# Attention stage: output matmuls issued four steps at a time, with a six-slot ring for the transposed probabilities

A Trainium2 kernel in raw Bass, reviewed for correctness before it was run.

## The reference

~~~python
import math
import jax, jax.numpy as jnp
from jax import lax
import numpy as np
D_MODEL = 1024
BATCH = 1
SEQ = 2048
DEPTH = 1
SSM_HEADS = 16
SSM_HEAD_DIM = 64
SSM_INNER = SSM_HEADS * SSM_HEAD_DIM
SSM_GROUPS = 4
SSM_HEADS_PER_GROUP = SSM_HEADS // SSM_GROUPS
SSM_STATE = 128
SSM_CONV = 4
SSM_CHUNK = 128
SSM_CONV_DIM = SSM_INNER + 2 * SSM_GROUPS * SSM_STATE
ATTN_HEAD_DIM = 64
ATTN_SLOTS = 8
ATTN_PATTERNS = ((128, 1), (512, 4), (2048, 16))
ATTN_GROUPS = len(ATTN_PATTERNS)
ATTN_Q_WIDTH = ATTN_GROUPS * ATTN_SLOTS * ATTN_HEAD_DIM
ATTN_KV_WIDTH = ATTN_SLOTS * ATTN_HEAD_DIM
ATTN_BLOCK = 128
SC_WIDTH = 512
SC_CONV = 3
N_BRANCH = 3
NORM_EPS = 1e-6
SPLITS = (
    SSM_INNER,
    SSM_CONV_DIM,
    SSM_HEADS,
    ATTN_Q_WIDTH,
    ATTN_KV_WIDTH,
    ATTN_KV_WIDTH,
    ATTN_KV_WIDTH,
    SC_WIDTH,
    SC_WIDTH,
    SC_WIDTH,
    SC_WIDTH,
    N_BRANCH * D_MODEL,
)
IN_WIDTH = sum(SPLITS)
SPLIT_OFFSETS = tuple(int(o) for o in np.cumsum(SPLITS)[:-1])
kernel_name = "hybrid_ssd_dilated_attn_shortconv"
def rms_norm(x, w):
    xf = x.astype(jnp.float32)
    y = xf * lax.rsqrt(jnp.mean(xf * xf, axis=-1, keepdims=True) + NORM_EPS)
    return (y * w.astype(jnp.float32)).astype(x.dtype)
def causal_depthwise_conv(x, w):
    k_width = w.shape[0]
    return lax.conv_general_dilated(
        x, w[:, None, :].astype(x.dtype), window_strides=(1,),
        padding=((k_width - 1, 0),), dimension_numbers=("NWC", "WIO", "NWC"),
        feature_group_count=x.shape[-1])
def ssd_scan(xdt, a, b_in, c_in):
    bsz, s = xdt.shape[:2]
    n_chunks = s // SSM_CHUNK
    def chunks(t):
        return jnp.moveaxis(t.reshape(bsz, n_chunks, SSM_CHUNK, *t.shape[2:]), 1, 0)
    causal = jnp.tril(jnp.ones((SSM_CHUNK, SSM_CHUNK), dtype=bool))[None, :, :, None, None]
    def step(state, inp):
        xc, ac, bc, cc = inp
        cs = jnp.cumsum(ac, axis=1)
        seg = cs[:, :, None] - cs[:, None, :]
        lmat = jnp.exp(jnp.where(causal, seg, -jnp.inf))
        cb = jnp.einsum("blgn,bsgn->blsg", cc, bc)
        y_diag = jnp.einsum("blsg,blsgj,bsgjp->blgjp", cb, lmat, xc)
        y_off = jnp.einsum("blgn,bgjpn,blgj->blgjp", cc, state, jnp.exp(cs))
        decay = jnp.exp(cs[:, -1:] - cs)
        new_state = (state * jnp.exp(cs[:, -1])[..., None, None]
                     + jnp.einsum("blgn,blgj,blgjp->bgjpn", bc, decay, xc))
        return new_state, y_diag + y_off
    state0 = jnp.zeros((bsz, SSM_GROUPS, SSM_HEADS_PER_GROUP, SSM_HEAD_DIM, SSM_STATE), jnp.float32)
    _, ys = lax.scan(step, state0, (chunks(xdt), chunks(a), chunks(b_in), chunks(c_in)))
    return jnp.moveaxis(ys, 0, 1).reshape(xdt.shape)
def ssd_branch(z, xbc, dt_raw, conv_w, conv_b, dt_bias, a_log, d_skip, norm_w):
    bsz, s, _ = xbc.shape
    xbc = jax.nn.silu(causal_depthwise_conv(xbc, conv_w) + conv_b.astype(xbc.dtype))
    gn = SSM_GROUPS * SSM_STATE
    xs = xbc[..., :SSM_INNER].astype(jnp.float32).reshape(
        bsz, s, SSM_GROUPS, SSM_HEADS_PER_GROUP, SSM_HEAD_DIM)
    b_in = xbc[..., SSM_INNER:SSM_INNER + gn].astype(jnp.float32).reshape(bsz, s, SSM_GROUPS, SSM_STATE)
    c_in = xbc[..., SSM_INNER + gn:].astype(jnp.float32).reshape(bsz, s, SSM_GROUPS, SSM_STATE)
    dt = jax.nn.softplus(dt_raw.astype(jnp.float32) + dt_bias.astype(jnp.float32))
    dt = dt.reshape(bsz, s, SSM_GROUPS, SSM_HEADS_PER_GROUP)
    a_neg = -jnp.exp(a_log.astype(jnp.float32)).reshape(SSM_GROUPS, SSM_HEADS_PER_GROUP)
    y = ssd_scan(xs * dt[..., None], dt * a_neg, b_in, c_in)
    y = y + xs * d_skip.astype(jnp.float32).reshape(SSM_GROUPS, SSM_HEADS_PER_GROUP, 1)
    yg = y.reshape(bsz, s, SSM_INNER) * jax.nn.silu(z.astype(jnp.float32))
    yg = yg.reshape(bsz, s, SSM_GROUPS, SSM_INNER // SSM_GROUPS)
    yg = yg * lax.rsqrt(jnp.mean(yg * yg, axis=-1, keepdims=True) + NORM_EPS)
    yg = yg.reshape(bsz, s, SSM_INNER) * norm_w.astype(jnp.float32)
    return yg.astype(z.dtype)
def dilated_window_attention(q, k, v, window, dilation):
    bsz, s, h, dh = q.shape
    n_back = window // dilation
    length = s // dilation
    n_blocks = -(-length // ATTN_BLOCK)
    padded = n_blocks * ATTN_BLOCK
    def residues(t):
        return t.reshape(bsz, length, dilation, h, dh).transpose(0, 2, 1, 3, 4)
    qr = jnp.pad(residues(q), ((0, 0), (0, 0), (0, padded - length), (0, 0), (0, 0)))
    qb = qr.reshape(bsz, dilation, n_blocks, ATTN_BLOCK, h, dh)
    def key_blocks(t):
        tr = jnp.pad(residues(t), ((0, 0), (0, 0), (ATTN_BLOCK, padded - length), (0, 0), (0, 0)))
        tr = tr.reshape(bsz, dilation, n_blocks + 1, ATTN_BLOCK, h, dh)
        return jnp.concatenate([tr[:, :, :-1], tr[:, :, 1:]], axis=3)
    kb = key_blocks(k)
    vb = key_blocks(v)
    q_idx = jnp.arange(ATTN_BLOCK)[:, None] + ATTN_BLOCK
    k_idx = jnp.arange(2 * ATTN_BLOCK)[None, :]
    diff = q_idx - k_idx
    band = (diff >= 0) & (diff <= n_back)
    key_pos = jnp.arange(n_blocks)[:, None] * ATTN_BLOCK - ATTN_BLOCK + k_idx
    valid = band[None] & (key_pos >= 0)[:, None, :]
    scores = jnp.einsum("brnqhd,brnkhd->brnhqk", qb, kb) * (ATTN_HEAD_DIM ** -0.5)
    scores = jnp.where(valid[None, None, :, None], scores, -jnp.inf)
    m = jnp.max(scores, axis=-1, keepdims=True)
    p = jnp.exp(scores - m)
    den = jnp.sum(p, axis=-1)
    o = jnp.einsum("brnhqk,brnkhd->brnqhd", p, vb) / jnp.moveaxis(den, -1, -2)[..., None]
    lse = jnp.moveaxis(m[..., 0] + jnp.log(den), -1, -2)
    o = o.reshape(bsz, dilation, padded, h, dh)[:, :, :length]
    o = o.transpose(0, 2, 1, 3, 4).reshape(bsz, s, h, dh)
    lse = lse.reshape(bsz, dilation, padded, h)[:, :, :length]
    lse = lse.transpose(0, 2, 1, 3).reshape(bsz, s, h)
    return o, lse
def attention_branch(q, k, v):
    bsz, s, _ = q.shape
    qf = q.astype(jnp.float32).reshape(bsz, s, ATTN_GROUPS, ATTN_SLOTS, ATTN_HEAD_DIM)
    kf = k.astype(jnp.float32).reshape(bsz, s, ATTN_SLOTS, ATTN_HEAD_DIM)
    vf = v.astype(jnp.float32).reshape(bsz, s, ATTN_SLOTS, ATTN_HEAD_DIM)
    outs, lses = [], []
    for g, (window, dilation) in enumerate(ATTN_PATTERNS):
        o, lse = dilated_window_attention(qf[:, :, g], kf, vf, window, dilation)
        outs.append(o)
        lses.append(lse)
    weights = jax.nn.softmax(jnp.stack(lses, axis=0), axis=0)
    out = jnp.sum(weights[..., None] * jnp.stack(outs, axis=0), axis=0)
    return out.reshape(bsz, s, ATTN_KV_WIDTH).astype(q.dtype)
def hybrid_layer(x, norm_pre, norm_post, w_in, ssm_conv_w, ssm_conv_b, dt_bias, a_log,
                 d_skip, ssm_norm, sc_conv_w, p_ssm, p_attn, p_sc, w_out):
    bsz, s, _ = x.shape
    h = rms_norm(x, norm_pre)
    proj = h @ w_in.astype(h.dtype)
    (z, xbc, dt_raw, q, k, v, g_attn, u, b_sc, c_sc, g_sc, merge) = jnp.split(
        proj, SPLIT_OFFSETS, axis=-1)
    y_ssm = ssd_branch(z, xbc, dt_raw, ssm_conv_w, ssm_conv_b, dt_bias, a_log, d_skip, ssm_norm)
    y_attn = attention_branch(q, k, v) * jax.nn.silu(g_attn)
    y_sc = b_sc * causal_depthwise_conv(c_sc * u, sc_conv_w) * jax.nn.silu(g_sc)
    gates = jax.nn.sigmoid(merge.astype(jnp.float32)).reshape(bsz, s, N_BRANCH, D_MODEL)
    merged = (gates[:, :, 0] * (y_ssm @ p_ssm.astype(y_ssm.dtype)).astype(jnp.float32)
              + gates[:, :, 1] * (y_attn @ p_attn.astype(y_attn.dtype)).astype(jnp.float32)
              + gates[:, :, 2] * (y_sc @ p_sc.astype(y_sc.dtype)).astype(jnp.float32))
    out = merged.astype(x.dtype) @ w_out.astype(x.dtype)
    return x + rms_norm(out, norm_post)
def setup_inputs(seed: int = 0) -> dict:
    key = jax.random.key(seed)
    ks = jax.random.split(key, 16)
    def nrm(k, shape, scale):
        return jax.random.normal(k, shape, jnp.float32) * scale
    x = nrm(ks[0], (BATCH, SEQ, D_MODEL), 1.0)
    norm_pre = 1.0 + nrm(ks[1], (DEPTH, D_MODEL), 0.05)
    norm_post = 1.0 + nrm(ks[2], (DEPTH, D_MODEL), 0.05)
    w_in = nrm(ks[3], (DEPTH, D_MODEL, IN_WIDTH), D_MODEL ** -0.5)
    ssm_conv_w = nrm(ks[4], (DEPTH, SSM_CONV, SSM_CONV_DIM), SSM_CONV ** -0.5)
    ssm_conv_b = nrm(ks[5], (DEPTH, SSM_CONV_DIM), 0.01)
    dt0 = jnp.exp(jax.random.uniform(ks[6], (DEPTH, SSM_HEADS), jnp.float32,
                                     math.log(1e-3), math.log(1e-1)))
    dt_bias = dt0 + jnp.log(-jnp.expm1(-dt0))
    a_log = jnp.log(jax.random.uniform(ks[7], (DEPTH, SSM_HEADS), jnp.float32, 1.0, 16.0))
    d_skip = 1.0 + nrm(ks[8], (DEPTH, SSM_HEADS), 0.05)
    ssm_norm = 1.0 + nrm(ks[9], (DEPTH, SSM_INNER), 0.05)
    sc_conv_w = nrm(ks[10], (DEPTH, SC_CONV, SC_WIDTH), SC_CONV ** -0.5)
    p_ssm = nrm(ks[11], (DEPTH, SSM_INNER, D_MODEL), SSM_INNER ** -0.5)
    p_attn = nrm(ks[12], (DEPTH, ATTN_KV_WIDTH, D_MODEL), ATTN_KV_WIDTH ** -0.5)
    p_sc = nrm(ks[13], (DEPTH, SC_WIDTH, D_MODEL), SC_WIDTH ** -0.5)
    w_out = nrm(ks[14], (DEPTH, D_MODEL, D_MODEL), D_MODEL ** -0.5)
    return {"x": x, "norm_pre": norm_pre, "norm_post": norm_post, "w_in": w_in,
            "ssm_conv_w": ssm_conv_w, "ssm_conv_b": ssm_conv_b, "dt_bias": dt_bias,
            "a_log": a_log, "d_skip": d_skip, "ssm_norm": ssm_norm, "sc_conv_w": sc_conv_w,
            "p_ssm": p_ssm, "p_attn": p_attn, "p_sc": p_sc, "w_out": w_out}
def reference(x, norm_pre, norm_post, w_in, ssm_conv_w, ssm_conv_b, dt_bias, a_log,
              d_skip, ssm_norm, sc_conv_w, p_ssm, p_attn, p_sc, w_out):
    for i in range(DEPTH):
        x = hybrid_layer(x, norm_pre[i], norm_post[i], w_in[i], ssm_conv_w[i], ssm_conv_b[i],
                         dt_bias[i], a_log[i], d_skip[i], ssm_norm[i], sc_conv_w[i],
                         p_ssm[i], p_attn[i], p_sc[i], w_out[i])
    return x
_drawn_inputs = setup_inputs
def setup_inputs(seed=0):
    import zlib
    import numpy as np
    out = dict(_drawn_inputs(seed))
    spreads = {}
    factors = {'ssm_conv_b': 6.037, 'd_skip': 9.164}
    for name, (base, spread) in spreads.items():
        noise = np.random.default_rng([zlib.crc32(name.encode()), seed]).standard_normal(out[name].shape)
        drawn = base * np.exp(spread * noise) if base else spread * noise
        out[name] = __import__('jax').numpy.asarray(drawn.astype(out[name].dtype))
    for name, factor in factors.items():
        out[name] = (out[name] * factor).astype(out[name].dtype)
    return out
~~~

## The kernel before

This version passed the check below.

Parts that the change does not touch are left out, as marked.

~~~python
import itertools
from contextlib import ExitStack
import concourse.bass as bass
from concourse import mybir
F32 = mybir.dt.float32
F32R = mybir.dt.float32r
ALU = mybir.AluOpType
ACT = mybir.ActivationFunctionType
P = 128
SEQ, DM = 2048, 1024
KC = DM // P
TILES = SEQ // P
BANK = 512
SPANS = SEQ // BANK
HEADS, HDIM, GROUPS, STATE = 16, 64, 4, 128
SSM = HEADS * HDIM
HALF = SEQ // 2
GW = SSM // GROUPS
SLOTS, PATTERNS = 8, ((128, 1), (512, 4), (2048, 16))
KV = SLOTS * HDIM
PAIR = 2 * HDIM
OUT_W = HDIM + 1
SC = 512
EPS = 1e-6
RUNS = 4
NEG = -1e30
C_Z = 0
C_XBC = C_Z + SSM
C_DT = C_XBC + SSM + 2 * GROUPS * STATE
C_Q = C_DT + HEADS
C_G = C_Q + 3 * KV + 2 * KV
C_U = C_G + KV
C_B, C_C, C_GSC = C_U + SC, C_U + 2 * SC, C_U + 3 * SC
C_MERGE = C_U + 4 * SC
IN_W = C_MERGE + 3 * DM
class Scope:
# ... lines 37 to 39 left out
    def sb(self, name, shape, dt=F32):
        return self.stack.enter_context(self.nc.sbuf_tensor(name, shape, dt))
    def ps(self, name, shape, dt=F32):
        return self.stack.enter_context(self.nc.psum_tensor(name, shape, dt))
    def sem(self, name):
        return self.stack.enter_context(self.nc.semaphore(name))
    def cleared_sem(self, name):
        self.cleared.append(self.nc.alloc_semaphore(name=name))
# ... lines 48 to 57 left out
def transpose_by_columns(pe, out, of, ident):
    for at in (slice(0, P // 2), slice(P // 2, P)):
        last = pe.transpose(out[at], of[:, at], ident, tile_position=(0, at.start))
    return last
def wait_alone(eng, sem, value, carrier):
    eng.wait_ge(sem, value)
    eng.sem_inc(carrier, 1)
PRODUCTS = SUMS = 7
FIRST_HALF = (("gates", 12), ("kv", 4), ("g", 2), ("q", 6), ("xbc", 8), ("sc", 8), ("z", 4))
SECOND_HALF = (("z", 4), ("q", 6), ("xbc", 8), ("sc", 8), ("g", 2), ("kv", 4))
SETS = [(kind, i, half) for half, kinds in enumerate((FIRST_HALF, SECOND_HALF)) for kind, n in kinds for i in range(n)]
NSETS = len(SETS)
TURN = sum(n for _, n in FIRST_HALF)
B11, B21, B12, B22 = range(4)
PAD = 4
# ... lines 73 to 102 left out
def projection_stage(nc, w, d, kept, wt, v, v_all, ident, eps, spare, keep):
    BPREP, TSTEP, DT, CHAIN = 1, 9, (41, 44), 46
    with ExitStack() as stack:
# ... lines 106 to 171 left out
        def weight(u, k):
# ... lines 173 to 175 left out
            return raw[u % 2 * 2 + which[1]][:, which[2] * 4:which[2] * 4 + 4].rearrange("p c n -> p (c n)")
        def wait_stage(eng, u, slot):
            n = stores_before(u, slot)
            if n:
                eng.wait_ge(stored[slot], 16 * n)
        def out_block(u, m, n):
            at = slice(n * BANK, (n + 1) * BANK)
# ... lines 183 to 190 left out
        with nc.Block() as block:
# ... lines 192 to 608 left out
            def _(dve):
# ... lines 610 to 709 left out
                for u in range(NSETS):
# ... lines 711 to 787 left out
                    if u - 1 in DT:
# ... lines 789 to 798 left out
                        if half:
                            dve.wait_ge(dt_made, 4)
                            stt(t1, t0, -1.0, t0, ALU.mult, ALU.max).then_inc(chain_dve, 1)
                    if u == CHAIN:
                        dve.wait_ge(chain_act, 3)
# ... lines 804 to 814 left out
                        dve.wait_ge(chain_dve, 7)
                        stt(v["dt"], t0, 0.0, t3, ALU.max, ALU.add).then_inc(step, 1)
                        dve.wait_ge(step, next(steps))
                        stt(v["a"].rearrange("p (c h) -> p c h", h=HEADS), v["dt"].rearrange("p (c h) -> p c h", h=HEADS), -1.0,
# ... lines 819 to 847 left out
def ssd_gates_stage(nc, w, d, h, wt, v, ident, eps, spare, keep, first):
    PAIRS, UNITS, ITEMS = TILES // 2, 3 * DM // P, 6
# ... lines 850 to 1171 left out
                        dve.wait_ge(skip_added, c + 1)
                        dve.wait_ge(z_transposed, c + 1)
                        tt(yg[:], ps_x[:], y[:], ALU.mult).then_inc(gated, 1)
                        dve.wait_ge(sdec_ready, c + 1)
                        dve.wait_ge(update_made, c + 2)
                        tt(state[:], ps_m[:], sdec[:], ALU.add).then_inc(state_made, 1)
                        dve.wait_ge(std_made, c + 1)
                        dve.reciprocal(rstd[:], std[:]).then_inc(rstd_made, 1)
                        dve.wait_ge(rstd_made, c + 1)
                        for g in range(GROUPS):
                            at = slice(g * GW, (g + 1) * GW)
                            last = stt(yn[:, at], yg[:, at], rstd[:, g:g + 1], norm_b[:, at], ALU.mult, ALU.mult)
                        last.then_inc(yn_made, 1)
def load_first_block(sp, w, d, raw, y_lo, loaded, part):
    if part < 2:
        for c in range(4 * part, 4 * part + 4):
            sp.dma_start(y_lo[c].bitcast(F32), d["y_ssm"][c, :, :HALF]).then_inc(loaded, 16)
        return
    for p, at, n in (("p_ssm", 0, 8), ("p_sc", 8, 4)):
        sp.dma_start(raw[:, at:at + n], w[p][0, :, :P].rearrange("(c p) n -> p c n", p=P)).then_inc(loaded, 16)
def load_weights_of(sp, w, raw, m, branches, loaded):
    for br in branches:
        _, p, at, n = BRANCHES[br]
        sp.dma_start(raw[:, at:at + n], w[p][0, :, m * P:(m + 1) * P].rearrange("(c p) n -> p c n", p=P)
                     ).then_inc(loaded[at > 0], 16)
def first_sc(work, c):
    return work[:].rearrange("p k t -> p (k t)")[:, c * HALF:(c + 1) * HALF]
FIRST_Y, FIRST_W, W_AHEAD, W_SPLIT = 4, 12, 5, 3
N_ATT, N_GT = 2 * 3 * (SLOTS // 2) * (PAIR + 4), KV // P * 2 * P
def first_y_hi(spare, c):
    return spare[:, c * HALF:(c + 1) * HALF]
def attention_stage(nc, w, d, ident, raw, y_lo, work, spare, first, split, att_all, handed, att_stored):
    NB, PAIRS = TILES, SLOTS // 2
    dil = [x[1] for x in PATTERNS]
    blocks = [[(r, n) for r in range(x) for n in range(SEQ // x // P)] for x in dil]
    steps = [(g, sl, b) for sl in range(2) for g in range(3) for b in range(0, NB, 2)]
    NS, NV = len(steps), 12
    SPAN = NB // 2
    ALL = NS * PAIRS
    FIRST = NV // 3
    stores = [1, dil[1], 1]
    v_at = {at + n + NS * i: (i + (g == 0), g, n) for i in range(PAIRS) for g, at in ((1, 0), (2, SPAN), (0, 4 * SPAN + 4))
            for n in range(NV // 3) if i + (g == 0) < PAIRS}
    turns = [("v", 0, 0, n) for n in range(FIRST)]
    for j in range(ALL + 2):
        turns += ([("v", *v_at[j])] if j in v_at else []) + ([("p", j - 2)] if j >= 2 else [])
    turn_of = {x: n for n, x in enumerate(turns)}
    v_turns = [x for x in turns if x[0] == "v"]
    with ExitStack() as stack:
        s = Scope(nc, stack)
        q_s = [spare[:, :SEQ], spare[:, SEQ:], s.sb("a_q", [P, SEQ], F32R)[:]]
        v_t, k_raw = work[:, 0], work[:, 1]
        v_runs = s.sb("a_vruns", [P, SEQ])
        k_hi, k_lo = split
        next_w_hi, next_w_lo = (x[:, 0].rearrange("p (c n) -> p c n", n=P)[:, :FIRST_W] for x in split)
        v_tok = s.sb("a_vt", [P, 3, NB, 2 * OUT_W])
        band, band_runs = s.sb("a_band", [P, 2, P]), s.sb("a_bandruns", [P, 2, P])
        zero = s.sb("a_zero", [P, 2, P])
        scores = s.sb("a_scores", [P, 4, 2, 2 * P])
        probs = s.sb("a_probs", [P, 4, 2, 2 * P])
        probs_t = s.sb("a_probst", [P, 4, 4, P])
        y_at = {ALL - SPAN * 2 + 2 + 4 * (c % 2) + SPAN * (c // 2): c for c in range(FIRST_Y)}
        att_rest = att_all[:].rearrange("p (g b q) -> p g b q", g=2, b=NB)
        att = [s.sb("a_att", [P, NB, PAIR + 4])[:], att_rest[:, 0], att_rest[:, 1]]
        ps_s = s.ps("a_pss", [P, 2, 2, 2 * P])
        ps_t = s.ps("a_pst", [P, 4, 4, P])
        ps_o = s.ps("a_pso", [P, 2, 4, P])
        q_loaded = [first["q0"], first["q1"], s.sem("a_q2_loaded")]
        next_loaded = s.sem("a_next_loaded")
        k_loaded, v_loaded, band_turn = first["k"], first["v"], s.sem("a_band_turn")
        v_ordered = s.sem("a_v_ordered")
        k_hi_made, v_turned, ones_made = (s.sem(n) for n in ("a_khi_r", "a_vT", "a_ones_r"))
        k_made = s.sem("a_k_made")
        s_made = s.sem("a_s_made")
        masked = s.sem("a_masked")
        exped = s.sem("a_exped")
        p_turned = s.sem("a_pT")
        t_taken = s.sems("a_t_taken", 2)
        o_made = s.sem("a_o_made")
        o_taken = s.sem("a_o_taken")
        stored = att_stored
        def width(g, b):
            return (1 if blocks[g][b][1] == 0 else 2) * P
        def strided(ap, g):
            return ap.rearrange("p (m r) -> p r m", r=dil[g])
        def keys_of(ap, g, r, first, n):
            if g == 0:
                return ap[:, first:first + n]
            blocks_at = slice(first * dil[g] // P, (first + n) * dil[g] // P)
            if g == 1:
                return ap.rearrange("p (b r i) -> p r b i", r=RUNS, i=P // RUNS)[:, r, blocks_at]
            return ap.rearrange("p (b r j s) -> p r s b j", r=RUNS, s=dil[2] // RUNS, j=P // dil[2])[
                :, r % RUNS, r // RUNS, blocks_at]
        def residues(ap, g):
            return ap.rearrange("p (r m) -> p r m", r=dil[g])
        def evacuate(eng, parity, copy, j):
            eng.wait_ge(p_turned, j + 5)
            eng.wait_ge(o_made, j + 1)
            n = turn_of["p", j]
            g, sl, b = steps[j % NS]
            if width(g, b) == width(g, b + 1) == 2 * P:
                copy(probs_t[:, j % 4], ps_t[:, n % 4]).then_inc(t_taken[parity], 1)
            elif width(g, b + 1) == P:
                copy(probs_t[:, j % 4, 1::2], ps_t[:, n % 4, 1::2]).then_inc(t_taken[parity], 1)
            else:
                copy(probs_t[:, j % 4, 1:], ps_t[:, n % 4, 1:]).then_inc(t_taken[parity], 1)
        def evacuate_v(eng, parity, copy, which):
            pair, g, quarter = which
            if pair:
                eng.wait_ge(o_made, NS * (pair - (g == 0)) + {0: 4 * SPAN + 4, 1: 1, 2: 4}[g])
            eng.wait_ge(v_turned, v_turns.index(("v", *which)) + 1)
            copy(v_tok[:, g, quarter * 4:quarter * 4 + 4].rearrange("p b (s q) -> p b s q", q=OUT_W)[:, :, :, :HDIM],
                 ps_t[:, turn_of["v", *which] % 4].rearrange("p b (s q) -> p b s q", q=HDIM)).then_inc(t_taken[parity], 1)
        def scored(unit, g):
            return NS // 2 * unit + SPAN * (g + 1) + NS // 2
        def quarter(n):
            return slice(n * SEQ // FIRST, (n + 1) * SEQ // FIRST)
        def split_hi(act, unit, sl):
            act.wait_ge(k_loaded, 32 * unit + 32)
            act.wait_ge(s_made, NS + NS // 2 * (unit - 1))
            act.activation(k_hi[:, sl], k_raw, ACT.Copy).then_inc(k_hi_made, 1)
        def split_first_hi(act, n):
            if n == 0:
                act.wait_ge(k_loaded, 32)
            act.activation(k_hi[:, 0, quarter(n)], k_raw[:, quarter(n)], ACT.Copy).then_inc(k_hi_made, 1)
        def split_first_lo(pool, n):
            pool.wait_ge(k_hi_made, n + 1)
            pool.tensor_tensor(k_lo[:, 0, quarter(n)], k_raw[:, quarter(n)], k_hi[:, 0, quarter(n)].bitcast(F32), ALU.subtract
                               ).then_inc(k_made, 1)
        def split_lo(pool, unit, sl):
            pool.wait_ge(k_hi_made, unit + FIRST)
            pool.tensor_tensor(k_lo[:, sl], k_raw, k_hi[:, sl].bitcast(F32), ALU.subtract).then_inc(k_made, 1)
        def order_values(pool, pair):
            pool.wait_ge(v_loaded, 16 * pair + 16)
            if pair:
                pool.wait_ge(v_turned, NV * pair)
                pool.wait_ge(v_ordered, FIRST * pair)
            for n in range(FIRST):
                at = slice(n * SEQ // FIRST, (n + 1) * SEQ // FIRST)
                pool.tensor_copy(runs(v_runs[:, at]), by_runs(v_t[:, at])).then_inc(v_ordered, 1)
        with nc.Block() as block:
            @block.sync
            def _(sp):
                def load_k(pair, sl, unit):
                    sp.wait_ge(k_made, unit + FIRST)
                    load_keys(sp, d, k_raw, pair, sl, k_loaded)
                def load_q(pair, sl, unit, g):
                    sp.wait_ge(s_made, scored(unit, g))
                    sp.dma_start(q_s[g].bitcast(F32), d["qs"][4 * g + pair, sl]).then_inc(q_loaded[g], 16)
                def store(i, g):
                    sp.wait_ge(o_taken, 24 * i + 12 + 4 * g + 6)
                    to = d["att"][g, :, i:i + 1]
                    for r in range(stores[g]):
                        if g == 1:
                            n = NB // dil[1]
                            sp.dma_start(to.rearrange("(n p r) o q -> r p n (o q)", p=P, r=dil[1])[r],
                                         att[g][:, r * n:(r + 1) * n]
                                         ).then_inc(stored[g], 16)
                        else:
                            order = "(n p) o q -> p n (o q)" if g == 0 else "(p n) o q -> p n (o q)"
                            sp.dma_start(to.rearrange(order, p=P), att[g]
                                         ).then_inc(stored[g], 16)
                def load_ahead():
                    sp.wait_ge(v_turned, NV * PAIRS)
                    sp.wait_ge(v_ordered, FIRST * PAIRS)
                    sp.wait_ge(k_made, 2 * PAIRS + FIRST)
# ... lines 1338 to 1363 left out
            def _(pool):
                pool.sem_inc(k_made, 1)
                pool.memset(v_tok[:].rearrange("p g b (s q) -> p (g b s) q", q=OUT_W)[:, :, HDIM:], 1.0
                            ).then_inc(ones_made, 1)
                pool.memset(zero[:], 0.0).then_inc(band_turn, 1)
# ... lines 1369 to 1392 left out
            def _(pe):
                pe.sem_inc(s_made, NS)
                pe.sem_inc(p_turned, 4)
                pe.sem_inc(o_made, 4)
                pe.wait_ge(ones_made, 1)
                def turn_values(which):
                    pair, g, quarter = which
                    n = turn_of["v", *which]
                    if g == 0:
                        pe.wait_ge(v_ordered, FIRST * pair + quarter + 1)
                    elif quarter == 0:
                        pe.wait_ge(v_loaded, 16 * pair + 16)
                    pe.wait_ge(t_taken[n % 2], n // 2 + 1)
                    for b in range(4):
                        r, m = blocks[g][quarter * 4 + b]
                        of = v_t if g else v_runs[:]
                        last = pe.transpose(ps_t[:, n % 4, b], strided(of, g)[:, r, m * P:(m + 1) * P], ident[:])
                    last.then_inc(v_turned, 1)
                def score(j):
                    g, sl, b = steps[j % NS]
                    unit = 2 * (j // NS) + sl
                    if b == 0:
                        pe.wait_ge(q_loaded[g], 16 * unit + 16)
                        if g == 0 and unit:
                            pe.wait_ge(k_made, unit + FIRST + 1)
                    if unit == 0 and g == 0:
                        pe.wait_ge(k_made, 2 + (b + 1) * FIRST // NB)
                    pe.wait_ge(masked, j + 1)
                    bank = ps_s[:, j % 2].rearrange("p e k -> p (e k)")
                    for e in range(2):
                        at = (b + e) * P
                        r, m = blocks[g][b + e]
                        n = width(g, b + e)
                        for k, first in ((k_hi, True), (k_lo, False)):
                            keys = keys_of(k[:, sl], g, r, (m + 1) * P - n, n)
                            last = pe.matmul(bank[:, (e + 1) * 2 * P - n:(e + 1) * 2 * P], q_s[g][:, at:at + P], keys,
                                             start=first, stop=not first)
                    last.then_inc(s_made, 1)
                def turn(j):
                    g, sl, b = steps[j % NS]
                    n = turn_of["p", j]
                    pe.wait_ge(exped, j + 5)
                    pe.wait_ge(t_taken[n % 2], n // 2 + 1)
                    for e in range(2):
                        for h in range(2 - width(g, b + e) // P, 2):
                            last = pe.transpose(ps_t[:, n % 4, 2 * e + h], probs[:, j % 4, e, h * P:(h + 1) * P],
                                                ident[:])
                    last.then_inc(p_turned, 1)
                def output(j):
                    g, sl, b = steps[j % NS]
                    n = turn_of["p", j]
                    if sl == 0 and b == 0:
                        for quarter in (2, 3):
                            v = turn_of["v", j // NS, g, quarter]
                            pe.wait_ge(t_taken[v % 2], v // 2 + 3)
                    pe.wait_ge(t_taken[n % 2], n // 2 + 3)
                    if j % 2 == 0:
                        pe.wait_ge(o_taken, j // 2 + 1)
                    for e in range(2):
                        first = 2 - width(g, b + e) // P
                        for h in range(first, 2):
                            last = matmul_by_columns(pe, ps_o[:, j // 2 % 2, (b + e) % 4, :OUT_W], probs_t[:, j % 4, 2 * e + h],
                                                     v_tok[:, g, b + e - 1 + h, sl * OUT_W:(sl + 1) * OUT_W],
                                                     start=h == first, stop=h == 1)
                    last.then_inc(o_made, 1)
                for n in range(FIRST):
                    turn_values((0, 0, n))
                for j in range(ALL + 4):
                    if j < ALL:
                        score(j)
                    if j in v_at:
                        turn_values(v_at[j])
                    if 2 <= j < ALL + 2:
                        turn(j - 2)
                    if j >= 4 and j % 2:
                        output(j - 5)
                        output(j - 4)
            @block.scalar
            def _(act):
                act.sem_inc(exped, 4)
                act.sem_inc(t_taken[1], 2)
                copy = lambda to, of: act.activation(to, of, ACT.Copy)
                for n in range(FIRST):
                    split_first_hi(act, n)
                    if n % 2:
                        evacuate_v(act, 1, copy, (0, 0, n))
                for j in range(ALL + 2):
                    if j < ALL:
                        g, sl, b = steps[j % NS]
                        act.wait_ge(masked, j + 3)
                        act.wait_ge(p_turned, j + 1)
                        for e in range(2):
                            n = width(g, b + e)
                            last = act.activation(probs[:, j % 4, e, 2 * P - n:], scores[:, j % 4, e, 2 * P - n:],
                                                  ACT.Exp, bias=att[g][:, b + e, 2 * OUT_W + sl:2 * OUT_W + sl + 1],
                                                  scale=-1.0)
                        last.then_inc(exped, 1)
                        unit = j // (NS // 2) + 1
                        if j % (NS // 2) == SPAN + 2 and unit < 2 * PAIRS:
                            split_hi(act, unit, unit % 2)
                    if j == ALL - 20:
                        act.wait_ge(next_loaded, 160)
                        act.wait_ge(s_made, NS + NS // 2 * (2 * PAIRS - 1))
                        copy(next_w_hi, raw[:, :FIRST_W]).then_inc(handed["w_hi"], 1)
                    if j in y_at:
                        c = y_at[j]
                        act.wait_ge(s_made, scored(2 * PAIRS, c * HALF // SEQ))
                        copy(first_y_hi(spare, c), y_lo[c].bitcast(F32)).then_inc(handed["y_hi"], 1)
                    if j in v_at and turn_of["v", *v_at[j]] % 2:
                        evacuate_v(act, 1, copy, v_at[j])
                    if j >= 2 and turn_of["p", j - 2] % 2:
                        evacuate(act, 1, copy, j - 2)
            @block.vector
            def _(dve):
                dve.sem_inc(masked, 2)
                dve.sem_inc(t_taken[0], 2)
                dve.sem_inc(o_taken, 2)
                for g in range(3):
                    dve.sem_inc(stored[g], 16 * stores[g])
                flat = lambda ap: ap.rearrange("p a k -> p (a k)")
                bands = [flat(band_runs[:]), flat(band[:]), flat(band[:])]
                order_values(dve, 0)
                dve.wait_ge(band_turn, 5)
                for n in range(0, FIRST, 2):
                    evacuate_v(dve, 0, dve.tensor_copy, (0, 0, n))
                for j in range(ALL + 5):
                    if j < ALL:
                        g, sl, b = steps[j % NS]
                        if j % SPAN == 0:
                            dve.wait_ge(stored[g], 16 * stores[g] * (j // NS + 1))
                        dve.wait_ge(exped, j + 1)
                        dve.wait_ge(s_made, j + 1 + NS)
                        for e in range(2):
                            n = width(g, b + e)
                            last = dve.tensor_tensor_reduce(
                                out=scores[:, j % 4, e, 2 * P - n:], in0=ps_s[:, j % 2, e, 2 * P - n:],
                                in1=bands[g][:, 2 * P - n:], scale=-HDIM ** -0.5, scalar=-NEG, op0=ALU.add, op1=ALU.min,
                                accum_out=att[g][:, b + e, 2 * OUT_W + sl:2 * OUT_W + sl + 1])
                        last.then_inc(masked, 1)
                    if j in v_at and turn_of["v", *v_at[j]] % 2 == 0:
                        evacuate_v(dve, 0, dve.tensor_copy, v_at[j])
                    if 2 <= j < ALL + 2 and turn_of["p", j - 2] % 2 == 0:
                        evacuate(dve, 0, dve.tensor_copy, j - 2)
                    if j >= 6 and j % 2 == 0:
                        grp = j // 2 - 3
                        g, sl, b = steps[2 * grp % NS]
                        dve.wait_ge(o_made, 2 * grp + 6)
                        dve.tensor_copy(att[g][:, b:b + 4, sl * OUT_W:(sl + 1) * OUT_W], ps_o[:, grp % 2, :, :OUT_W]
                                        ).then_inc(o_taken, 1)
FIRST_SC = 8
BRANCHES = [("y_ssm", "p_ssm", 0, 8), ("y_sc", "p_sc", 8, 4), ("y_attn", "p_attn", 12, 4)]
def merge_branches_stage(nc, w, d, ident, raw, y_lo_of_ssd, work, spare, split_keys, att_all, total_odd, acc,
                         handed, att_stored, stored, out_ahead, parts):
    NM, UNITS, LATE, FULL, SECOND, SSM_N = DM // P, 20, 4, 8, 12, 8
    with ExitStack() as stack:
        s = Scope(nc, stack)
        y_hi_of_rest, y_lo_of_rest = s.sb("b_yhi", [P, 12, HALF], F32R), s.sb("b_ylo", [P, 8, HALF], F32R)
        y_hi = [first_y_hi(spare, c) for c in range(FIRST_Y)] + [y_hi_of_rest[:, c] for c in range(12)]
        w_hi, w_lo = (x[:].rearrange("p k (c n) -> p k c n", n=P) for x in split_keys)
        att = att_all[:, :N_ATT].rearrange("p (t g a q) -> p t g a q", t=2, g=3, q=PAIR + 4)
        g_t = att_all[:, N_ATT:N_ATT + N_GT].rearrange("p (q t) -> p q t", t=2 * P)
        flat = work[:].rearrange("p k t -> p (k t)")
        gate = flat[:, :3 * HALF].rearrange("p (b t) -> p b t", b=3)
        total = [flat[:, 3 * HALF:], total_odd[:]]
        top = s.sb("b_top", [P, 2, SLOTS])
        low = s.sb("b_low", [P, 2, 3, SLOTS])
        ex = s.sb("b_ex", [P, 2, 3, SLOTS])
        den = s.sb("b_den", [P, 2, SLOTS])
        ps = s.ps("b_ps", [P, KV // P, 2 * P])
        y_lo = y_lo_of_ssd + [y_lo_of_rest[:, c] for c in range(8)]
        y_raw = [lo.bitcast(F32) for lo in y_lo]
        sc_raw = {FIRST_SC + c: first_sc(work, c) for c in range(4)}
        ow_hi, ow_raw, m_raw, m_hi, m_lo = output_buffers(raw, work, spare, split_keys, att_all)
        att_loaded, g_loaded, low_made, ex_made, step, ex_scaled, part_made, part2_made, o_half, o_made, ya_hi_made = (
            s.sem("b_" + n) for n in ("att_loaded", "g_loaded", "low_r", "ex_r", "step", "exs_r", "part_r", "part2_r",
                                      "ohalf_r", "o_r", "yahi_r"))
        y_loaded = s.sems("b_y_loaded", 8)
        gate_loaded, gate_made, acc_made = (s.sems("b_" + n, 3) for n in ("gate_loaded", "gate_r", "acc_r"))
        partial_loaded, raw_loaded = s.sems("b_partial_loaded", 2), handed["raw_loaded"]
        w_hi_made, w_made, y_hi_made, y0_made = (handed[n] for n in ("w_hi", "w", "y_hi", "y0"))
        y1_made, share_made = s.sem("b_y1_r"), s.sem("b_share_r")
        w_first_hi, w_first_made = s.sem("b_wfirst_hi"), s.sem("b_wfirst_r")
        turned = s.sem("b_turned")
        gated = s.sem("b_gated")
        ya_made = s.sem("b_ya_r")
        y_stored = s.sem("b_y_stored")
        summed = s.sem("b_summed")
        acc_taken = s.sems("b_acc_taken", 3)
        late_loaded = s.sems("b_late_loaded", 4)
        o1_half, o1_made = s.sem("b_o1half_r"), s.sem("b_o1_r")
        def halves(t, g):
            return att[:, t, g, :, :2 * OUT_W].rearrange("p a (s q) -> p a s q", q=OUT_W)[:, :, :, :HDIM]
        def whole(t):
            return att[:, t, 1, :, :PAIR].rearrange("p a (s q) -> p a s q", q=HDIM)
        def share(t, g):
            return ex[:, t, g].rearrange("p (a s) -> p a s", s=2).unsqueeze(3).to_broadcast([P, SLOTS // 2, 2, HDIM])
        def chunks_of(u):
            return slice(0, 12) if u < LATE else slice(12, 16) if u < FULL else slice(0, 16)
        def raw_of(u, at):
            turn = 4 * (u - LATE + 1) % 16 if LATE <= u < FULL else 0
            return raw[:, turn - 4:turn] if turn else raw[:, at]
        def lanes(u, k):
            return [(0, 0), (1, 1)] if u < LATE else [(k, 2)] if u < FULL else [(0, 0), (1, 1), (2, 2)]
        def raw_count(u, part):
            return 16 * u if u < LATE else 16 * (u - 4) if part == 0 else 32 * u - 176
        def whole_unit(u):
            return u if u < LATE else u - 4
        with nc.Block() as block:
            @block.sync
            def _(sp):
# ... lines 1603 to 1622 left out
                def load_att(pair):
                    if pair:
                        sp.wait_ge(o_made, pair)
                        sp.wait_ge(o1_made, pair)
                    for g in (0, 2, 1):
# ... lines 1628 to 1632 left out
                def load_late(u):
                    k = u % 2
                    sp.wait_ge(summed, max(u, LATE + 1))
                    load_gate(k, 2, u - LATE, 0)
                    sp.wait_ge(stored[k], 16 * (u // 2) + 16)
# ... lines 1638 to 1641 left out
                for u in range(SECOND):
# ... lines 1643 to 1650 left out
                    for lane, br in lanes(u, k) if merging else ():
                        if u == 0:
                            sp.wait_ge(y0_made, FIRST_SC + lane + 1)
                        sp.wait_ge(summed, u + 1 if u < LATE else max(9, 2 * u - (7 if lane == 2 else 8)))
                        load_gate(lane, br, m, 0)
                    if merging:
# ... lines 1657 to 1714 left out
            def _(pool):
# ... lines 1716 to 1728 left out
                def weigh(pair):
# ... lines 1730 to 1735 left out
                    pool.wait_ge(part2_made, pair + 1)
                    tt(whole(0), window(0), window(2), ALU.add).then_inc(o_made, 1)
                for u in range(SECOND):
                    split(u + 1, (u + 1) % 2, chunks_of(u + 1))
# ... lines 1740 to 1751 left out
            def _(act):
# ... lines 1753 to 1755 left out
                act.sem_inc(w_first_hi, 1)
                copy = lambda to, of: act.activation(to, of, ACT.Copy)
                def hi_of_y(chunks):
                    for c in chunks:
                        act.wait_ge(y_loaded[c // 2], 32)
                        copy(y_hi[c], y_raw[c]).then_inc(y_hi_made, 1)
                def split(u, k, at, raw_at):
                    if isinstance(u, int) and LATE <= u < FULL:
# ... lines 1764 to 1773 left out
                    if at.start == 0:
                        first = slice(0, SSM_N)
                        copy(w_hi[:, k, first], raw[:, first]).then_inc(w_first_hi, 1)
                        act.wait_ge(raw_loaded[1], raw_at[1])
                        at = slice(SSM_N, at.stop)
                    copy(w_hi[:, k, at], raw_of(u if at.start == 12 else 0, at)).then_inc(w_hi_made, 1)
                def shares_of_windows(pair):
                    act.wait_ge(low_made, pair + 1)
                    act.activation(ex[:], low[:], ACT.Exp, scale=-1.0).then_inc(ex_made, 1)
                def scale_windows(pair):
                    act.wait_ge(ex_scaled, pair + 1)
                    for g in (1, 2):
                        for a in range(SLOTS // 2):
                            for h in range(2):
                                part = att[:, 1, g, a, h * OUT_W:h * OUT_W + HDIM]
                                last = act.activation(part, part, ACT.Copy, scale=ex[:, 1, g, 2 * a + h:2 * a + h + 1])
                    last.then_inc(share_made, 1)
# ... lines 1791 to 1795 left out
                for c in range(FIRST_Y, SSM_N):
                    copy(y_hi[c], y_raw[c]).then_inc(y_hi_made, 1)
                for u in range(SECOND):
                    split(u + 1, (u + 1) % 2, chunks_of(u + 1), [raw_count(u + 1, part) for part in range(2)])
                    if u == 0:
                        act.wait_ge(handed["sc_loaded"], 64)
                        for c in sc_raw:
                            copy(y_hi[c], sc_raw[c]).then_inc(y_hi_made, 1)
                    if u < LATE or u > FULL:
                        shares_of_windows(u if u < LATE else u - LATE)
# ... lines 1806 to 1826 left out
                act.wait_ge(acc_made[0], UNITS - 2)
                copy(m_hi[:, 0], m_raw[0]).then_inc(parts["m_hi"], 1)
                for c in range(W_SPLIT):
                    act.wait_ge(out_ahead[1 + c], 16)
                    copy(ow_hi[c], ow_raw[c]).then_inc(parts["w_hi"], 1)
            @block.tensor
            def _(pe):
                pe.sem_inc(turned, 1)
                def products(u, k, first):
                    if first != LATE:
                        pe.wait_ge(w_first_made, u + 1 if first < LATE else u - 3)
                    for lane, br in lanes(first, k):
# ... lines 1839 to 1854 left out
                        if first in (0, FULL) and lane == 1:
                            pair = u if first == 0 else u - LATE
                            pe.wait_ge(o_made, pair + 1)
                            pe.wait_ge(o1_made, pair + 1)
                            pe.wait_ge(gated, pair + 1)
# ... lines 1860 to 1868 left out
            def _(dve):
# ... lines 1870 to 1874 left out
                def weigh(pair):
                    of = lambda g, at: att[:, :, g, :, 2 * OUT_W + at:2 * OUT_W + at + 2]
                    sums = lambda t: att[:, t, :, :, :2 * OUT_W].rearrange("p g a (s q) -> p g a s q", q=OUT_W)[:, :, :, :, HDIM]
                    slots = lambda ap: ap.rearrange("p t (a s) -> p t a s", s=2)
                    windows = lambda ap: ap.rearrange("p g (a s) -> p g a s", s=2)
# ... lines 1880 to 1884 left out
                    for t in range(2):
                        last = tt(windows(low[:, t]), att[:, t, :, :, 2 * OUT_W:2 * OUT_W + 2], windows(
                            top[:, t].unsqueeze(1).to_broadcast([P, 3, SLOTS])), ALU.subtract)
                    last.then_inc(low_made, 1)
# ... lines 1889 to 2127 left out
def build(nc, w, out):
    def scratch(name, shape):
        return nc.dram_tensor(name, shape, F32, kind="Internal").ap()
# ... lines 2131 to 2177 left out
INS = ("x", "norm_pre", "norm_post", "w_in", "ssm_conv_w", "ssm_conv_b", "dt_bias", "a_log", "d_skip", "ssm_norm",
       "sc_conv_w", "p_ssm", "p_attn", "p_sc", "w_out")
def kernel(**inputs):
# ... lines 2181 to 2185 left out
    w = {name: nc.dram_tensor(name, a.shape, F32, kind="ExternalInput").ap() for name, a in arrays.items()}
    out = nc.dram_tensor("out", (1, SEQ, DM), F32, kind="ExternalOutput").ap()
# ... lines 2188 to 2190 left out
~~~

## The change

The attention stage's output products on the tensor engine are gathered into runs of four steps instead of two, so that the engine changes less often between scores, transposes and output products. To hold the transposed probabilities until they are used, `probs_t` grows from four to six slots. Its reuse wait on `o_made` is loosened to match. The vector engine's evacuation of `ps_o` moves to two consecutive trips after each run of four, and its loop is lengthened to drain the last groups.

~~~diff
--- before.py
+++ after.py
@@ -1228,9 +1228,9 @@
         band, band_runs = s.sb("a_band", [P, 2, P]), s.sb("a_bandruns", [P, 2, P])
         zero = s.sb("a_zero", [P, 2, P])
         scores = s.sb("a_scores", [P, 4, 2, 2 * P])
         probs = s.sb("a_probs", [P, 4, 2, 2 * P])
-        probs_t = s.sb("a_probst", [P, 4, 4, P])
+        probs_t = s.sb("a_probst", [P, 6, 4, P])
         y_at = {ALL - SPAN * 2 + 2 + 4 * (c % 2) + SPAN * (c // 2): c for c in range(FIRST_Y)}
         att_rest = att_all[:].rearrange("p (g b q) -> p g b q", g=2, b=NB)
         att = [s.sb("a_att", [P, NB, PAIR + 4])[:], att_rest[:, 0], att_rest[:, 1]]
         ps_s = s.ps("a_pss", [P, 2, 2, 2 * P])
@@ -1265,17 +1265,17 @@
         def residues(ap, g):
             return ap.rearrange("p (r m) -> p r m", r=dil[g])
         def evacuate(eng, parity, copy, j):
             eng.wait_ge(p_turned, j + 5)
-            eng.wait_ge(o_made, j + 1)
+            eng.wait_ge(o_made, max(j - 1, 1))
             n = turn_of["p", j]
             g, sl, b = steps[j % NS]
             if width(g, b) == width(g, b + 1) == 2 * P:
-                copy(probs_t[:, j % 4], ps_t[:, n % 4]).then_inc(t_taken[parity], 1)
+                copy(probs_t[:, j % 6], ps_t[:, n % 4]).then_inc(t_taken[parity], 1)
             elif width(g, b + 1) == P:
-                copy(probs_t[:, j % 4, 1::2], ps_t[:, n % 4, 1::2]).then_inc(t_taken[parity], 1)
+                copy(probs_t[:, j % 6, 1::2], ps_t[:, n % 4, 1::2]).then_inc(t_taken[parity], 1)
             else:
-                copy(probs_t[:, j % 4, 1:], ps_t[:, n % 4, 1:]).then_inc(t_taken[parity], 1)
+                copy(probs_t[:, j % 6, 1:], ps_t[:, n % 4, 1:]).then_inc(t_taken[parity], 1)
         def evacuate_v(eng, parity, copy, which):
             pair, g, quarter = which
             if pair:
                 eng.wait_ge(o_made, NS * (pair - (g == 0)) + {0: 4 * SPAN + 4, 1: 1, 2: 4}[g])
@@ -1450,9 +1450,9 @@
                         pe.wait_ge(o_taken, j // 2 + 1)
                     for e in range(2):
                         first = 2 - width(g, b + e) // P
                         for h in range(first, 2):
-                            last = matmul_by_columns(pe, ps_o[:, j // 2 % 2, (b + e) % 4, :OUT_W], probs_t[:, j % 4, 2 * e + h],
+                            last = matmul_by_columns(pe, ps_o[:, j // 2 % 2, (b + e) % 4, :OUT_W], probs_t[:, j % 6, 2 * e + h],
                                                      v_tok[:, g, b + e - 1 + h, sl * OUT_W:(sl + 1) * OUT_W],
                                                      start=h == first, stop=h == 1)
                     last.then_inc(o_made, 1)
                 for n in range(FIRST):
@@ -1463,11 +1463,11 @@
                     if j in v_at:
                         turn_values(v_at[j])
                     if 2 <= j < ALL + 2:
                         turn(j - 2)
-                    if j >= 4 and j % 2:
-                        output(j - 5)
-                        output(j - 4)
+                    if j >= 4 and j % 4 == 3:
+                        for n in range(j - 7, j - 3):
+                            output(n)
             @block.scalar
             def _(act):
                 act.sem_inc(exped, 4)
                 act.sem_inc(t_taken[1], 2)
@@ -1514,9 +1514,9 @@
                 order_values(dve, 0)
                 dve.wait_ge(band_turn, 5)
                 for n in range(0, FIRST, 2):
                     evacuate_v(dve, 0, dve.tensor_copy, (0, 0, n))
-                for j in range(ALL + 5):
+                for j in range(ALL + 7):
                     if j < ALL:
                         g, sl, b = steps[j % NS]
                         if j % SPAN == 0:
                             dve.wait_ge(stored[g], 16 * stores[g] * (j // NS + 1))
@@ -1532,10 +1532,10 @@
                     if j in v_at and turn_of["v", *v_at[j]] % 2 == 0:
                         evacuate_v(dve, 0, dve.tensor_copy, v_at[j])
                     if 2 <= j < ALL + 2 and turn_of["p", j - 2] % 2 == 0:
                         evacuate(dve, 0, dve.tensor_copy, j - 2)
-                    if j >= 6 and j % 2 == 0:
-                        grp = j // 2 - 3
+                    if j >= 9 and j % 4 in (1, 2):
+                        grp = (j - 9) // 4 * 2 + (j % 4 == 2)
                         g, sl, b = steps[2 * grp % NS]
                         dve.wait_ge(o_made, 2 * grp + 6)
                         dve.tensor_copy(att[g][:, b:b + 4, sl * OUT_W:(sl + 1) * OUT_W], ps_o[:, grp % 2, :, :OUT_W]
                                         ).then_inc(o_taken, 1)
~~~

## The check

The check is the build for the chip, then a run in the instruction-level simulator with its race detector on. The run must end, and the outputs must be finite and agree with the reference within bounds. The ways it can end:

A. it passes
B. a data race: two accesses to the same memory (SBUF, PSUM or DRAM) that nothing orders, a PSUM bank conflict among them
C. a semaphore race: a wait that different increments can meet, or an increment or clear that is not ordered with a wait and can change what the wait sees
D. deadlock or hang: instructions wait on each other for ever, whether the build finds the cycle, the simulator stops, or the run times out
E. NaN or inf turns up in an output or on the way
F. wrong values: finite, but they differ from the reference by more than the check allows
G. a read of memory that was never written or still holds another tile's data, or an access out of bounds
H. the build refuses the kernel: no space, an operand or instruction that the hardware rules do not allow, or a check of the builder such as low-precision accumulation
I. the chip stops the program with an error

## The review, before the run

Constants: `NS` = 48, `ALL` = 192, `SPAN` = 8, `FIRST` = 4. `o_made` starts at 4, so it stands at k + 5 after `output(k)`.

**`probs_t` ring.** Slot j % 6 was last read by `output(j-6)`, which leaves `o_made` at j − 1. The wait is `max(j - 1, 1)`, which is exact. All three writes and the matmul's read use `j % 6`. `output(j-6)` is always issued in an earlier PE trip than `turn(j)`. Safe.

**Output trips.** `j % 4 == 3` from j = 7 to 195 emits outputs 0..191 once each. Each waits for its own evacuation through `t_taken[n % 2]` ≥ `n // 2 + 3`. Safe.

**`ps_o`.** Each group of two outputs fills one bank, and there are two banks. `output(j)` waits `o_taken` ≥ `j // 2 + 1`, which means group j/2 − 2 has been copied. DVE takes groups 0 and 1 at j = 9 and 10, and PE needs them at j = 11. The last is group 95 at j = 198, inside `range(ALL + 7)`. Safe.

**`att` stores.** DVE waits for `stored[g]` of the previous pair at j = 48, 56 and 64. The last groups those stores need are copied at j = 38, 46 and 54. Safe.

**SBUF.** `probs_t` grows by 4 KiB per partition. The stage's own tensors now total 81,536 bytes. The merge stage's own total is about 82,432, and it receives the same shared buffers. Space should hold.

**`v_tok` reuse, the least trusted place.** `evacuate_v` is unchanged: `eng.wait_ge(o_made, NS * (pair - (g == 0)) + {0: 4 * SPAN + 4, 1: 1, 2: 4}[g])`. These values must be tested against the new issue order.

- g = 0, at j = 48i + 36: it needs `output(48i+31)`, issued at PE trip 48i + 35. Safe.
- g = 2, at j = 48i + 8: it needs `output(48i-1)`, issued at trip 48i + 3. Safe.
- g = 1, at j = 48i: it needs `o_made` ≥ 48i + 1, which is `output(48i-4)`. The old code issued that at trip 48i + 1. The new code issues it with its group of four at trip 48i + 3.

Work g = 1 out for pair 1:

- PE trip 47 runs outputs 40..43, so `o_made` is 48.
- `("v",1,1,0)` is turn 62: four initial turns, 12 value turns and 46 probability turns precede it. Being even, it is evacuated by DVE.
- DVE in trip 48 finishes its reduction, then waits in `evacuate_v` for `o_made` ≥ 49.
- PE goes on: turn 62 and turn 63 (p46) in trip 48, then turn 64 (v 1,1,1) and turn 65 (p47) in trip 49. These need turns 58 to 61 evacuated, which they are.
- In trip 50, `score(50)` needs `masked` ≥ 51, which reduction 48 gives. Then `turn_values((1,1,2))` is turn 66 and reuses bank 66 % 4 = 2, which is turn 62's bank.
- It waits `pe.wait_ge(t_taken[n % 2], n // 2 + 1)`, so `t_taken[0]` ≥ 34. That value comes only from evacuating turn 62 (2 + 32).
- DVE needs `output(44)` to raise `o_made` to 49. PE issues it in trip 51, behind the blocked turn 66.

PE waits for DVE and DVE waits for PE. Only `output` raises `o_made` beyond its initial 4, so nothing breaks the cycle.

The value 49 is stricter than the data needs. The last read of `v_tok[:, 1]` by pair 0 is `output(39)`, which leaves `o_made` at 44. The spare margin was harmless when outputs came in twos, and it closes the cycle when they come in fours.

Pair 0 skips this wait through `if pair:`, so the first 48 steps run. No race or bad value was found before the stop, and the arithmetic is unchanged.

Chances: A 3%, B 1%, C 1%, D 92%, E 0.5%, F 0.5%, G 0.5%, H 1%, I 0.5%.

Forecast: D

## The result

The version deadlocked.

~~~text
DeadlockException: Deadlock detected!
simulate(): machine quiescent with 14 timeline(s) still parked — deadlock:
  core 0 I-16309: parked on SemWait { wait: SyncWait { sync_type: semaphore, id: 180, ant_name: Some("a_o_taken"), wait_mode: sem_ge_imm, wait_value: Some(26), wait_reg: None }, receive_overhead_ns: 0 }
  core 0 I-16441: parked on SemWait { wait: SyncWait { sync_type: semaphore, id: 169, ant_name: Some("a_khi_r"), wait_mode: sem_ge_imm, wait_value: Some(7), wait_reg: None }, receive_overhead_ns: 35 }
  core 0 I-16444: parked on DeviceAcquire { device: Engine { engine: Pool, component: WAIT_STAGE }, role: OTHER, parts: DeviceParts { mask: 65535, mode: 0 } }
  core 0 I-17456: parked on DeviceAcquire { device: Engine { engine: PE, component: WAIT_STAGE }, role: OTHER, parts: DeviceParts { mask: 65535, mode: 0 } }
  core 0 I-17456: parked on SemWait { wait: SyncWait { sync_type: semaphore, id: 177, ant_name: Some("a_t_taken0"), wait_mode: sem_ge_imm, wait_value: Some(34), wait_reg: None }, receive_overhead_ns: 29 }
  core 0 I-17457: parked on DeviceAcquire { device: Engine { engine: PE, component: WAIT_STAGE }, role: OTHER, parts: DeviceParts { mask: 65535, mode: 0 } }
  core 0 I-17458: parked on DeviceAcquire { device: Engine { engine: PE, component: WAIT_STAGE }, role: OTHER, parts: DeviceParts { mask: 65535, mode: 0 } }
  core 0 I-17459: parked on DeviceAcquire { device: Engine { engine: PE, component: WAIT_STAGE }, role: OTHER, parts: DeviceParts { mask: 65535, mode: 0 } }
  core 0 I-17461: parked on DeviceAcquire { device: Engine { engine: PE, component: WAIT_STAGE }, role: OTHER, parts: DeviceParts { mask: 65535, mode: 0 } }
  core 0 I-20544: parked on SemWait { wait: SyncWait { sync_type: semaphore, id: 174, ant_name: Some("a_masked"), wait_mode: sem_ge_imm, wait_value: Some(52), wait_reg: None }, receive_overhead_ns: 4 }
  core 0 I-21747: parked on SemWait { wait: SyncWait { sync_type: semaphore, id: 179, ant_name: Some("a_o_made"), wait_mode: sem_ge_imm, wait_value: Some(49), wait_reg: None }, receive_overhead_ns: 11 }
  Core 0: DVE waits for PE, PE waits for DVE.
  The program has branches, so an instruction said to be still to come may never run.
  Core 0: DVE is stuck at I-21747 (EventSemaphore, just before kernel.py:1283): a_o_made (Sem179) is 48 and must be >= 49. PE I-17486 (Matmult, kernel.py:56) would add 1, but comes 25 instructions after I-17456, where PE is stuck; 147 more instructions would add to it.
[cut]
~~~

## The repair

A later version passed the same check. Against the failing version:

~~~diff
--- before.py
+++ after.py
@@ -1272,19 +1272,19 @@
             if width(g, b) == width(g, b + 1) == 2 * P:
                 copy(probs_t[:, j % 6], ps_t[:, n % 4]).then_inc(t_taken[parity], 1)
             elif width(g, b + 1) == P:
                 copy(probs_t[:, j % 6, 1::2], ps_t[:, n % 4, 1::2]).then_inc(t_taken[parity], 1)
             else:
                 copy(probs_t[:, j % 6, 1:], ps_t[:, n % 4, 1:]).then_inc(t_taken[parity], 1)
         def evacuate_v(eng, parity, copy, which):
             pair, g, quarter = which
             if pair:
-                eng.wait_ge(o_made, NS * (pair - (g == 0)) + {0: 4 * SPAN + 4, 1: 1, 2: 4}[g])
+                eng.wait_ge(o_made, NS * (pair - (g == 0)) + {0: 4 * SPAN + 4, 1: -4, 2: 4}[g])
             eng.wait_ge(v_turned, v_turns.index(("v", *which)) + 1)
             copy(v_tok[:, g, quarter * 4:quarter * 4 + 4].rearrange("p b (s q) -> p b s q", q=OUT_W)[:, :, :, :HDIM],
                  ps_t[:, turn_of["v", *which] % 4].rearrange("p b (s q) -> p b s q", q=HDIM)).then_inc(t_taken[parity], 1)
         def scored(unit, g):
             return NS // 2 * unit + SPAN * (g + 1) + NS // 2
         def quarter(n):
             return slice(n * SEQ // FIRST, (n + 1) * SEQ // FIRST)
         def split_hi(act, unit, sl):
             act.wait_ge(k_loaded, 32 * unit + 32)
~~~

## Why

The fault is the new issue order of the output products, `if j >= 4 and j % 4 == 3:` with `for n in range(j - 7, j - 3):`. It meets a line the change left alone, `eng.wait_ge(o_made, NS * (pair - (g == 0)) + {0: 4 * SPAN + 4, 1: 1, 2: 4}[g])`.

`o_made` starts at 4 and each output adds one, so it is k + 5 after `output(k)`. For pair 1 and g = 1 the wait is 48 + 1 = 49, which needs `output(44)`. Before the change, `output(44)` was issued in PE trip 49. Now outputs 40 to 43 go out in trip 47 and outputs 44 to 47 only in trip 51.

The two places, in code order:

- **DVE, trip 48.** After reduction 48 it enters `evacuate_v` for `(1, 1, 0)` and waits for `o_made` ≥ 49. Its increment of `t_taken[0]` sits on the copy behind that wait.
- **PE, trip 50.** `turn_values((1, 1, 2))` comes before trip 51's `output(44)`. Four initial turns, 12 value turns and p0 to p45 precede `(1, 1, 0)`, so that value turn is turn 62. Then p46 is 63, `(1, 1, 1)` is 64, p47 is 65 and `(1, 1, 2)` is 66. Turn 66 reuses bank 66 % 4 = 2, which holds turn 62, and waits for `t_taken[0]` ≥ 66 // 2 + 1 = 34. The initial 2 plus even turns 0 to 60 give 33.

So PE waits for DVE to empty turn 62, and DVE waits for an output that PE would issue one trip later.

The tool's numbers agree:

- PE is parked on `a_t_taken0` at 34.
- DVE is parked just before kernel.py:1283 with `a_o_made` at 48, needing 49. Counted from the hunk headers, line 1283 is the copy in `evacuate_v`.
- A value of 48 is 4 + 44, so outputs 0 to 43 are done. One further increment plus "147 more" makes the remaining 148 outputs.

The other semaphore waits in the printed part of the log are victims. `a_masked` at 52 is ScalarE's `j + 3` in trip 49. `a_o_taken` at 26 is `store(0, 2)`: 12 + 8 + 6. `a_khi_r` at 7 is `split_lo` of unit 3, whose `split_hi` ScalarE reaches only at trip 58.

The repair changes one entry, `1: 1` to `1: -4`. The wait becomes 44 for pair 1, which is `output(39)`, issued in PE trip 43. DVE therefore passes in trip 48.

This is a cure, not a silenced check. Among the steps of a pair, g = 1 occupies 8 to 15 and 32 to 39, so `output(39)` is the last reader of `v_tok[:, 1]` for pair 0. The bound 44 = 39 + 5 is exact, and it repeats every `NS` for later pairs. The other two entries were already exact: 36 for `output(31)` and 52 for `output(47)`. The repaired version passed the check with the race detector on.

The six slots of `probs_t`, the wait `max(j - 1, 1)` and the later `ps_o` copies are left unchanged by the repair.

The evidence does not settle how small the change to the entry could be. An entry of 0 would ask for 48, which `o_made` had already reached, so by this arithmetic it should also break the cycle (not run). Keeping the old entry and issuing outputs in twos on the six-slot ring was not run either.

## On a chip

A chip would hang too: each engine sits at a semaphore wait that only an instruction behind the other engine's wait can satisfy. This rests on the code's waits and on the Trainium skill's "Debugging Trainium Hangs", which names unsatisfiable semaphore waits as a cause of hangs. Its "TensorE: Matmul & The Clock Gate" says that only weight loads are pulled ahead while matmuls stay in program order, so reordering would not free the later output.

## The review in hindsight

The review was right in letter and in cause. The deciding step was to take the unchanged `evacuate_v` and test each of its three constants against the new issue order: "g = 1, at j = 48i: it needs `o_made` ≥ 48i + 1, which is `output(48i-4)`", now issued at trip 48i + 3 instead of 48i + 1.

A late wait alone is not a deadlock, so the second step mattered as much. The review followed PE onward through turns 62 to 66 until bank 2 came round again, and found the wait for `t_taken[0]` ≥ 34. The tool reports exactly 34 on PE and 48 against 49 on DVE.

The review also gave 44 as the value the data needs, which is what the repair's `-4` yields for pair 1. Its findings that the `probs_t` ring and the `ps_o` order are safe agree with the repaired version, which kept both and passed. There is no real flaw to name.

## What to carry to other kernels

When instructions are issued in larger batches, list every wait on the semaphore they raise, including waits in lines the change does not touch. For each, compute which trip now reaches the value. Then check whether the issuing engine must first pass a wait that the waiter releases, itself or through another engine, such as the reuse of a PSUM bank. A wait value stricter than the last real reader can pass for a long time and close a cycle once batching delays the increments, so compare each value with what the last reader leaves. Unless another wait already covers the last reader, a lower value would let data be overwritten before it is read, and even the exact value must still be checked for a cycle.
